# A change to a kernel

A Trainium2 kernel in raw Bass. Each change is traced through the code before it is run; then its result is given, and at the end why.

## The inputs

From the reference program:

~~~python
D_MODEL = 2048
BATCH = 1
SEQ = 256
DEPTH = 1
D_INNER_A = 3 * D_MODEL // 2
HEAD_DIM_A = 64
N_HEADS_A = D_INNER_A // HEAD_DIM_A
N_GROUPS_A = 8
HEADS_PER_GROUP = N_HEADS_A // N_GROUPS_A
D_STATE_A = 128
CONV_A = 4
CHUNK = 256
CONV_DIM_A = D_INNER_A + 2 * N_GROUPS_A * D_STATE_A
D_S5 = D_MODEL // 2
S5_GROUP = 16
N_GROUPS_S5 = D_S5 // S5_GROUP
S5_STATE = 64
D_FF = 256 * ((8 * D_MODEL // 3 + 255) // 256)
CONV_FFN = 3
EPS = 1e-6
DT_MIN = 1e-3
DT_MAX = 1e-1
EIG_MAX = -1e-4
IN_COLS = D_INNER_A + CONV_DIM_A + N_HEADS_A + D_S5 + 2 * D_MODEL
kernel_name = "hybrid_ssd_s5_gated_convffn"
~~~

The reference program's inputs, by name, type and shape:

~~~text
x: float32 [1, 256, 2048]
norm_mix_w: float32 [1, 2048]
w_in: float32 [1, 2048, 13360]
conv_a_w: float32 [1, 4, 5120]
conv_a_b: float32 [1, 5120]
dt_bias: float32 [1, 48]
a_log: float32 [1, 48]
d_a: float32 [1, 48]
norm_a_w: float32 [1, 3072]
w_proj_a: float32 [1, 3072, 2048]
s5_lam_re: float32 [1, 64, 64]
s5_lam_im: float32 [1, 64, 64]
s5_log_dt: float32 [1, 64]
s5_b_re: float32 [1, 64, 64, 16]
s5_b_im: float32 [1, 64, 64, 16]
s5_c_re: float32 [1, 64, 16, 64]
s5_c_im: float32 [1, 64, 16, 64]
s5_d: float32 [1, 1024]
w_s5_glu: float32 [1, 1024, 4096]
w_out: float32 [1, 2048, 2048]
norm_ffn_w: float32 [1, 2048]
w_up: float32 [1, 2048, 11264]
conv_ffn_w: float32 [1, 3, 11264]
conv_ffn_b: float32 [1, 11264]
w_down: float32 [1, 5632, 2048]
norm_final_w: float32 [2048]
~~~

## The kernel

This version passes the check below. Parts that the changes do not touch are left out, as marked.

~~~python
import math
from contextlib import ExitStack
import numpy as np
import concourse.bass as bass
from concourse import mybir
F32, F32R, I32 = mybir.dt.float32, mybir.dt.float32r, mybir.dt.int32
ALU, ACTF = mybir.AluOpType, mybir.ActivationFunctionType
ds = bass.ds
P = 128
L = 256
D_MODEL, D_INNER, D_S5, D_FF = 2048, 3072, 1024, 5632
HEADS, GROUPS = 48, 8
# ... lines 13 to 17 left out
KT = D_MODEL // P
S5T = 32
RING = 4
UNIT = 4 * 256
ML = L + P
# ... lines 23 to 34 stand in the diff
_at = 0
for _n, _w in (("norm_mix", 16), ("norm_ffn", 16), ("norm_final", 16), ("norm_a", 24), ("d_a", 24),
               ("conv_a_w", 160), ("conv_a_b", 40), ("conv_f_w", 264), ("conv_f_b", 88), ("s5_d", 8)):
    PARM[_n] = _at
    _at += _w
# ... lines 40 to 47 stand in the diff
class Tally:
    def __init__(self, eng, sem):
        self.eng, self.sem, self.n, self.i, self.per, self.start = eng, sem, 0, None, 0, 0
    def enter(self, i, per, first=0):
        self.i, self.per, self.first, self.start = i, per, first, self.n
    def leave(self, turns):
        assert self.n - self.start == self.per, f"{self.n - self.start} steps in a turn, not {self.per}"
        self.i, self.n = None, self.start + (turns - self.first) * self.per
    def begun(self, ins):
        ins.then_inc(self.sem, 1)
        self.n += 1
    def hold(self, but=0):
        n = self.n - but
        self.eng.wait_ge(self.sem, n if self.i is None else self.i * self.per + (n - self.first * self.per))
# ... lines 62 to 64 left out
def build_program(nc, a, out):
    ctx = ExitStack()
    with ctx:
        base = nc.sbuf_base + -nc.sbuf_base % 64
        room = nc.sbuf_usable_end - base
        K = 1024
        def at(name, shape, dt, off):
            size = 4 * math.prod(shape[1:])
            assert off + size <= room, (name, off, size, room)
            return nc.alloc_sbuf_tensor_at(name, shape, dt, offset=base + off)
        raw = at("raw", [P, RING, UNIT], F32, 0)
        whi = at("whi", [P, RING, UNIT], F32R, 16 * K)
        wlo = at("wlo", [P, RING, UNIT], F32R, 32 * K)
        act16 = at("act16", [P, KT, 2 * L], F32R, 48 * K)
# ... lines 79 to 82 left out
        ff = at("ff", [P, 60, 2 * L], F32R, 48 * K)
# ... lines 84 to 116 left out
        mask = at("mask", [P, ML], F32, W + 16896)
        mask_in = at("mask_in", [P, ML], F32, W + 18432)
        ident = at("ident", [P, P], F32, W + 19968)
        dtt = at("dtt", [P, 2, HEADS], F32, W + 20480)
        dtx, dte, dtd = (at(n, [P, P], F32, 126 * K + k * 512) for k, n in enumerate(("dtx", "dte", "dtd")))
# ... lines 122 to 127 stand in the diff
        hw = at("hw", [P, 2, L], F32, 189 * K)
        hsum = at("hsum", [P, 2, L], F32, C)
        fsum = at("fsum", [P, 2, 2, L], F32, C)
        tsum = at("tsum", [P, 2, L], F32, C + 2048)
        bst = at("bst", [P, L], F32, C + 2048)
# ... lines 133 to 135 left out
        sq = at("sq", [P, 2, L], F32, 185 * K)
# ... lines 137 to 139 left out
        ones = at("ones", [P, P], F32, C + 9856)
# ... lines 141 to 151 left out
        SUM_T, ROOT_T = psum[:, 4:6, 0:1], psum[:, 6, 0:L]
# ... lines 153 to 155 left out
        def sem(name):
            return ctx.enter_context(nc.semaphore(name))
        x_in, w_in = [[sem(f"{n}{k}") for k in range(4)] for n in ("x_in", "w_in")]
        parm_in, s5_in, h_in, out_done, scr_w = map(sem, ("parm_in", "s5_in", "h_in", "out_done", "scr_w"))
        dec_in = [sem("dec_in0"), sem("dec_in1")]
        hi_ready, lo_ready, unit_used, hsum_ready, sum_ready = map(
# ... lines 162 to 166 left out
        xsq_ready, sq_ready, sqacc_ready, ns_ready, rs_ready, v_ready, vhi_ready, vlo_ready = map(
# ... lines 168 to 170 left out
        wdt_in, wdt_ready, dts_ready, dt_half, dt_sum, dt_scaled = map(
            sem, ("wdt_in", "wdt_ready", "dts_ready", "dt_half", "dt_sum", "dt_scaled"))
        s5_square, s5_inv, s5p_ready, u_ready, iota_ready, angm_ready = map(
            sem, ("s5_square", "s5_inv", "s5p_ready", "u_ready", "iota_ready", "angm_ready"))
        ubs_ready, ncz_ready, bu_used, modulus_ready = map(
            sem, ("ubs_ready", "ncz_ready", "bu_used", "modulus_ready"))
        th_ready, sincos, bu_ready, ang_ready, tab_ready, x5_ready, y5_ready, cz_ready, y5_out, y5_gelu, y5_hi, y5_lo = map(
            sem, ("th_ready", "sincos", "bu_ready", "ang_ready", "tab_ready", "x5_ready", "y5_ready", "cz_ready",
                  "y5_out", "y5_gelu", "y5_hi", "y5_lo"))
        tap_ready = sem("tap_ready")
        z_done, conv_done, xbc_done, staged, cb_ready, xp_ready, scan_ready, exp_ready, m_ready, y_ready = map(
            sem, ("z_done", "conv_done", "xbc_done", "staged", "cb_ready", "xp_ready", "scan_ready", "exp_ready",
                  "m_ready", "y_ready"))
        half_hi, half_lo = sem("half_hi"), sem("half_lo")
        ns_free, late_sum, late_h = map(sem, ("ns_free", "late_sum", "late_h"))
        ident_ready, sum_t_ready, root_ready, inv_ready, row_ready = map(
            sem, ("ident_ready", "sum_t_ready", "root_ready", "inv_ready", "row_ready"))
        ysum_ready, yz_ready, ysq_ready, yns_ready, yrs_ready, yv_ready, yhi_ready, ylo_ready = map(
            sem, ("ysum_ready", "yz_ready", "ysq_ready", "yns_ready", "yrs_ready", "yv_ready", "yhi_ready", "ylo_ready"))
        ga_sig, gb_sig, glu_sig, m_sum, m_hi, m_lo, conv2_done, silu2_done, f_sum, f_hi, f_lo = map(
            sem, ("ga_sig", "gb_sig", "glu_sig", "m_sum", "m_hi", "m_lo", "conv2_done", "silu2_done", "f_sum",
# ... lines 192 to 204 stand in the diff
            return psum[:, b:b + 2, :]
        def merged(t, c):
            at_c = t % 2 * L
            return gates[:, t // 2 + 4 * c, :, at_c:at_c + L]
        @block.sync
        def _(sp):
            def up_write(c):
                sp.wait_ge(up_free, c + 1)
                for q in range(4):
                    sp.dma_start(blocks_at[:, :, q, :].rearrange("j p x -> p j x"),
                                 flat[32 * q:32 * q + 32, :, :, :, :].rearrange("p j s t b -> p j (s t b)")
                                 ).then_inc(up_written, 16)
            def up_fetch(c):
                sp.wait_ge(up_written, c * 64 + 64)
                sp.dma_start(quad[:, :, :, :, :].rearrange("p q s t b -> p (q s t b)"),
                             blocks_at.rearrange("j p q x -> (j p) (q x)")).then_inc(up_read, 16)
            for c in range(4):
                sp.dma_start(xin[:, 4 * c:4 * c + 4, :], a["x"][:, 4 * c:4 * c + 4, :]).then_inc(x_in[c], 16)
                sp.dma_start(raw[:, c, :], a["w_u"][c]).then_inc(w_in[c], 16)
# ... lines 224 to 231 left out
            for name in list(PHASES)[1:]:
                groups, quads, per = PHASES[name]
# ... lines 234 to 236 left out
                if name == "up":
                    w = a["w_up"].rearrange("(c g q) p (h n) -> c q h p g n", g=2, q=quads, h=2)
                    def up_units(i):
                        for j in range(4 * quads):
                            n, c, q, half = UNIT0[name] + j, j // (2 * quads), j % (2 * quads) // 2, j % 2
                            sp.wait_ge(lo_ready, i * (4 * quads) + (n - RING + 1))
                            sp.dma_start(raw[:, n % RING, :].rearrange("p (g n) -> p g n", g=2),
                                         w[ds(i * 2 + c, 1), q, half].rearrange("o p g n -> (o p) g n")
                                         ).then_inc(w_in[n % RING], 16)
# ... lines 246 to 254 left out
                    continue
                if name in TOKEN_MAJOR:
                    w = a["w_" + name].rearrange("(c g q) p (h n) -> c q h p g n", g=2, q=quads, h=2)
                    for j in range(groups * quads):
                        n, c, q, half = UNIT0[name] + j, j // (2 * quads), j % (2 * quads) // 2, j % 2
                        sp.wait_ge(lo_ready, n - RING + 1)
# ... lines 261 to 277 stand in the diff
                        n = UNIT0[name] + j
                        sp.wait_ge(lo_ready, i * (per * quads) + (n - RING + 1))
                        at_j = 4 + j if name == "u" else j
                        sp.dma_start(raw[:, n % RING, :],
                                     a["w_" + name][ds(i * (per * quads) + at_j, 1), :, :]
                                     .rearrange("o p n -> (o p) n")).then_inc(w_in[n % RING], 16)
                        if name == "u" and 2 <= j < 10:
                            if j == 2:
                                sp.wait_ge(const_ready, 3)
                            r, g = (j - 2) // 2, j % 2
                            row = 32 * r + 16 * g
                            sp.dma_start(bz[row:row + 16, :, 64 * g:64 * g + 64],
                                         a["s5_b"][2 * r + g]).then_inc(b0_in, 16)
            for c, (k0, k1) in list(enumerate(PIECES))[::2]:
                sp.wait_ge(v_ready, 4 + c + 1)
                sp.dma_start(out[:, k0:k1, :], vn[:, k0:k1, :]).then_inc(out_done, 16)
            sp.wait_ge(out_done, 16 * len(PIECES))
        @block.gpsimd
        def _(pool):
# ... lines 297 to 301 left out
            def load_b(blk):
                for r in range(4):
                    for g in range(2):
                        row = 32 * r + 16 * g
# ... lines 306 to 332 left out
            def mul(to, x, y, op=ALU.mult):
                step.done(G.tensor_tensor(to, x, y, op))
# ... lines 335 to 479 left out
        def _(act):
            step = Tally(act, act_step)
            fn = nc.scalar.activation
            def split_hi(n, ahead=0):
                s = n % RING
                act.wait_ge(w_in[s], ahead * (16 // RING) + 16 * (n // RING + 1))
                if n >= RING:
                    act.wait_ge(unit_used, ahead + (n - RING + 1))
                fn(whi[:, s, :], raw[:, s, :], ACTF.Copy).then_inc(hi_ready, 1)
            def take_hsum(g, end, gi=0, ui=0):
                act.wait_ge(unit_used, ui + end)
                if g:
                    act.wait_ge(sum_ready, gi + g)
                fn(hsum[:, :, :], sums(g, 1), ACTF.Copy).then_inc(hsum_ready, 1)
# ... lines 494 to 497 left out
            def phase(name):
                groups, quads, per = PHASES[name]
# ... lines 500 to 522 left out
            def group_hsum(name, i, r):
                _, per, quads, u0, g0 = phase(name)
# ... lines 525 to 562 left out
            def group_tap(name, i, r):
                _, per, quads, u0, g0 = phase(name)
# ... lines 565 to 576 left out
            def group_silu(name, i, r):
                _, per, quads, u0, g0 = phase(name)
# ... lines 579 to 601 left out
            def mixer_turn(name, i, blk, prev):
                _, per, quads, u0, g0 = phase(name)
                start = prev[0] == "u"
                for r in range(per):
# ... lines 606 to 608 left out
                    last = name == "bc" and i == 1 and r == per - 1
# ... lines 610 to 642 left out
            def gate_turn(i, prev, last=False):
                u0 = UNIT0["gate"] + i * 8
# ... lines 645 to 692 left out
            def proj_turn(c):
                u0 = UNIT0["proj"] + c * 12
# ... lines 695 to 719 left out
            def merged_hi(c):
                act.wait_ge(m_turned, c + 1)
                fn(act16[:, 2 * c:2 * c + 2, 0:L], MT[c % 2].rearrange("p (k n) -> p k n", k=2), ACTF.Copy
                   ).then_inc(m_hi, 1)
            def glu_turn(c):
                u0 = UNIT0["glu"] + c * 4
# ... lines 726 to 728 left out
                for j in range(4):
                    split_hi(u0 + j + RING)
                    if c and j == 2:
                        merged_hi(c - 1)
                glu_sigmoid(c)
            for c in range(8):
                glu_turn(c)
            def weighed_h_hi(g):
# ... lines 737 to 770 stand in the diff
                    act.wait_ge(up_written, c * 64)
                for t in range(2):
                    ins = fn(flat[:, :, :, t, :].rearrange("p j s b -> p s j b"),
                             chunk_banks("up", cc)[:, t, :].rearrange("p (s j b) -> p s j b", s=4, j=4), ACTF.Copy)
                ins.then_inc(up_free, 1)
# ... lines 776 to 778 left out
            def ff_hi(c, skip):
                act.wait_ge(f_sum, c + 1)
                fn(ff[:, ds(c * 2 + skip, 2), 0:L], fsum[:, :, 0, :], ACTF.Copy).then_inc(f_hi, 1)
            def up_step(j, moved=None, cc=0, gated=None, skip=0):
                if moved is not None and j == 1:
                    take_blocks(moved, cc)
                if gated is not None and j == 4:
                    ff_silu(gated)
                if gated is not None and j == 6:
                    ff_hi(gated, skip)
            def up_turn(i, cc, *steps):
                u0 = UNIT0["up"] + cc * 8
# ... lines 791 to 797 stand in the diff
            up_turn(0, 1, 0, 0)
            def up_pair(i, skip):
                up_turn(i, 0, i * 2 - 1, 1, i * 2 - 2, skip)
                up_turn(i, 1, i * 2, 0, i * 2 - 1, skip)
            up_pair(1, 0)
            with act.Fori(2, 5) as i:
                up_pair(i, 0)
            up_pair(5, KT)
            with act.Fori(6, N_UP // 2) as i:
                up_pair(i, KT)
            def up_end(j):
                if j < 8:
# ... lines 810 to 833 stand in the diff
                act.wait_ge(v_ready, 4 + c + 1)
                act.dma_start(out[:, k0:k1, :], vn[:, k0:k1, :]).then_inc(out_done, 16)
            act.wait_ge(out_done, 16 * len(PIECES))
        @block.vector
        def _(dve):
            step = Tally(dve, dve_step)
            V = nc.vector
            def split_lo(n, ahead=0):
                s = n % RING
                dve.wait_ge(hi_ready, ahead + (n + 1))
                V.tensor_tensor(wlo[:, s, :], raw[:, s, :], whi[:, s, :], ALU.subtract).then_inc(lo_ready, 1)
            def add_halves(to, g, gi=0):
                dve.wait_ge(hsum_ready, gi + (g + 1))
                V.tensor_tensor(to, sums(g, 0), hsum[:, :, :], ALU.add).then_inc(sum_ready, 1)
# ... lines 848 to 853 left out
            def mul(to, x, y, op=ALU.mult):
                step.done(V.tensor_tensor(to, x, y, op))
# ... lines 856 to 952 left out
            def phase(name):
                groups, quads, per = PHASES[name]
# ... lines 955 to 980 left out
            def conv_pair(to, tile, taps, w, b, ready, tap_done=False, frm=cpad, only=None):
                for k in only or range(taps - (2 if tap_done else 1), -1, -1):
                    off = 3 - (taps - 1) + k
                    for t in range(2):
                        src, q = frm[:, t, off:off + L], tile + t
# ... lines 986 to 999 left out
            def group_sums(name, i, r):
                _, per, quads, u0, g0 = phase(name)
# ... lines 1002 to 1007 left out
            def group_conv(name, i, r):
                _, per, quads, u0, g0 = phase(name)
# ... lines 1010 to 1028 left out
            def mixer_turn(name, i, blk, prev):
                _, per, quads, u0, g0 = phase(name)
                start = prev[0] == "u"
                for r in range(per):
# ... lines 1033 to 1035 left out
                    last = name == "bc" and i == 1 and r == per - 1
# ... lines 1037 to 1079 left out
            def gate_turn(i, prev, first_scan=False, next_scan=True):
                u0 = UNIT0["gate"] + i * 8
# ... lines 1082 to 1158 left out
            def proj_turn(c):
                u0 = UNIT0["proj"] + c * 12
# ... lines 1161 to 1176 left out
            def merge(c):
                val_gate = chunk_banks("glu", c).rearrange("p t (g v n) -> p t g v n", g=2, v=2)
                dve.wait_ge(glu_sig, c + 1)
                V.tensor_tensor(hsum[:, :, :].rearrange("p t (g n) -> p t g n", g=2), val_gate[:, :, :, 0, :],
                                tsum[:, :, :].rearrange("p t (g n) -> p t g n", g=2), ALU.mult).then_inc(glu_free, 1)
                dve.wait_ge(glu_free, c + 1)
# ... lines 1183 to 1185 left out
                V.tensor_tensor(merged(c, 0), merged(c, 0), hsum[:, :, :], ALU.add).then_inc(m_sum, 1)
            def merged_lo(c):
                dve.wait_ge(m_hi, c + 1)
                to = act16[:, 2 * c:2 * c + 2, :]
                V.tensor_tensor(to[:, :, L:2 * L], MT[c % 2].rearrange("p (k n) -> p k n", k=2), to[:, :, 0:L],
                                ALU.subtract).then_inc(m_lo, 1)
            def glu_turn(c):
                u0 = UNIT0["glu"] + c * 4
                for j in range(4):
                    split_lo(u0 + j + RING)
                    if c and j == 2:
                        merged_lo(c - 1)
                merge(c)
# ... lines 1199 to 1213 stand in the diff
                dve.wait_ge(hwhi_ready, g + 1)
# ... lines 1215 to 1221 stand in the diff
                    V.tensor_tensor(h[:, k, :], sums(g, 1)[:, t, :], h[:, k, :], ALU.add).then_inc(late_h, 1)
                else:
                    mul(h[:, k, :], sums(g, 1)[:, t, :], h[:, k, :], ALU.add)
                    dve.wait_ge(late_sum, 3)
                    for half in (slice(0, P), slice(P, L)):
# ... lines 1227 to 1265 stand in the diff
            def ff_lo(c, skip):
                dve.wait_ge(f_hi, c + 1)
                to = ff[:, ds(c * 2 + skip, 2), :]
                V.tensor_tensor(to[:, :, L:2 * L], fsum[:, :, 0, :], to[:, :, 0:L], ALU.subtract).then_inc(f_lo, 1)
                dve.wait_ge(f_lo, c + 1)
# ... lines 1271 to 1285 left out
            def up_step(j, turned=None, gated=None, skip=0):
# ... lines 1287 to 1292 left out
                if turned is not None and j == 6:
                    up_turned_back(turned)
                if turned is not None and j == 7:
                    up_scaled(turned)
            def up_turn(i, cc, *steps):
                u0 = UNIT0["up"] + cc * 8
# ... lines 1299 to 1304 stand in the diff
            def up_pair(i, skip):
                up_turn(i, 0, i * 2 - 1, i * 2 - 2, skip)
                up_turn(i, 1, i * 2, i * 2 - 1, skip)
            up_pair(1, 0)
            with dve.Fori(2, 5) as i:
# ... lines 1310 to 1313 left out
            with dve.Fori(6, N_UP // 2) as i:
                step.enter(i, 22, 6)
                up_pair(i, KT)
                step.leave(N_UP // 2)
            def up_end(j):
                if j < 8:
# ... lines 1320 to 1347 stand in the diff
            dve.wait_ge(row_ready, 1)
            for k0, k1 in PIECES:
                row = ROOT_T.rearrange("p (o n) -> p o n", o=1).to_broadcast([P, k1 - k0, L])
                V.tensor_tensor(vn[:, k0:k1, :], vn[:, k0:k1, :], row, ALU.mult).then_inc(v_ready, 1)
# ... lines 1352 to 1365 stand in the diff
                        pe.wait_ge(xwlo_ready, row + 1)
                        pe.wait_ge(half_lo if k < 2 else lo_ready, n + 1)
                    x = act[:, row + (KT if name == "down" and row >= KT else 0), :]
                    first, last = q == 0 and k == 0, q == quads - 1 and k == 3
                    tiles = range(2)
                    def cols(t):
                        return slice(k * L + t * P, k * L + t * P + P)
                    for t in tiles:
                        mm(psum[:, b + t, :], whi[:, s, cols(t)], x, start=first, stop=False)
                    for t in tiles:
                        ins = mm(psum[:, b + t, L:2 * L], wlo[:, s, cols(t)], x[:, 0:L], start=False, stop=last)
                ins.then_inc(unit_used, 1)
            def unit_tokens(name, c, j, act, i=0):
                n = UNIT0[name] + c * (2 * PHASES[name][1]) + j
                pe.wait_ge(lo_ready, i * 16 + (n + 1))
                if j == 0 and name == "up":
                    if isinstance(i, int):
# ... lines 1383 to 1388 stand in the diff
                        pe.wait_ge(sum_ready, GROUP0["gate"] - 1 + at_c)
                    for before, free in (("gate", gate_free), ("proj", proj_free), ("glu", glu_free)):
                        if CHUNK0[before] <= at_c - 2 < CHUNK0[before] + PHASES[before][0] // 2:
                            pe.wait_ge(free, at_c - 2 - CHUNK0[before] + 1)
                banks = chunk_banks(name, c)
# ... lines 1394 to 1401 stand in the diff
                ins.then_inc(unit_used, 1)
            def turn_merged(c):
                pe.wait_ge(identm_ready, 1)
                pe.wait_ge(m_sum, c + 1)
                if c >= 2:
                    pe.wait_ge(m_lo, c - 1)
                for k in range(2):
                    for t in range(2):
                        ins = nc.tensor.transpose(MT[c % 2][:, k * L + t * P:k * L + t * P + P],
                                                  merged(c, 0)[:, t, k * P:k * P + P], ident_m[:, :])
                ins.then_inc(m_turned, 1)
# ... lines 1413 to 1533 left out
            pe.wait_ge(y5_lo, 1)
            for c in range(8):
                for j in range(4):
                    unit_tokens("glu", c, j, yb_hl)
                    if c and j == 2:
# ... lines 1539 to 1545 stand in the diff
                    if t == 0:
                        pe.wait_ge(lo_ready, n + 1)
                    for k in range(4):
                        x, w = ff[:, 4 * q + k + KT, :], slice(k * L + t * P, k * L + t * P + P)
                        end = q == quads - 1 and k == 3
# ... lines 1551 to 1556 left out
                if t == 1:
                    for q in (quads - 2, quads - 1):
                        s = (UNIT0["down"] + (2 * per - 1) * quads + q) % RING
                        for k in range(4):
                            x, w = ff[:, 4 * q + k + KT, 0:L], slice(k * L + P, k * L + 2 * P)
# ... lines 1562 to 1604 stand in the diff
            for t in range(2):
                mm(SUM_T[:, t, :], sqacc[:, 0, t * P:t * P + P], ones[:, 0:1], start=True, stop=False)
            for t in range(2):
                pe.wait_ge(sq_ready, 17 + t)
                ins = mm(SUM_T[:, t, :], sq[:, 1, t * P:t * P + P], ones[:, 0:1], start=False, stop=True)
# ... lines 1610 to 1629 left out
def kernel(**inputs):
# ... lines 1631 to 1633 left out
    w_in = v["w_in"][0]
# ... lines 1635 to 1669 left out
~~~

## The check

Each version is built for the chip and then run in the instruction-level simulator with its race detector on. The run must end, and the outputs must be finite and agree with the reference within bounds. A version can fail by a data race, a semaphore race, a deadlock, NaN or inf, wrong values, a read of memory that it has not written, or a refusal by the build. The simulator fills memory that was never written with NaN and refuses most reads of bytes that still belong to an earlier tile.

## Change 1, to the kernel above

~~~diff
--- before.py
+++ after.py
@@ -23,12 +23,16 @@
 PHASES = {"u0": (1, 4, 1), "u": (3, 4, 3), "zx": (24, 4, 4), "bc": (8, 4, 4), "gate": (16, 4, 2),
           "proj": (8, 6, 2), "glu": (16, 2, 2), "out": (8, 4, 2), "up": (44, 4, 2), "down": (8, 11, 4)}
 TOKEN_MAJOR = ("gate", "proj", "glu", "up")
+MIXED = ("out", "down")
 UNIT0, GROUP0, CHUNK0, N_UNITS, N_ALL, N_CHUNKS = {}, {}, {}, 0, 0, 0
 for _n, (_g, _q, _b) in PHASES.items():
     UNIT0[_n], GROUP0[_n], CHUNK0[_n] = N_UNITS, N_ALL, N_CHUNKS
     N_UNITS += _g * _q
     if _n in TOKEN_MAJOR:
         N_CHUNKS += _g // 2
+    elif _n in MIXED:
+        N_CHUNKS += 3
+        N_ALL += 2
     else:
         N_ALL += _g
 PARM = {}
@@ -40,8 +44,6 @@
 N_PARM = _at
 PIECES = [(0, 1), (1, 2)] + [(k, k + 2) for k in range(2, KT, 2)]
 N_UP = PHASES["up"][0] // 2
-DOWN_ORDER = [(0, q) for q in range(10)] + [(1, q) for q in range(9)] + [(0, 10), (1, 9), (1, 10)]
-DOWN_ORDER += [(r, q) for r in (2, 3) for q in range(11)]
 LOG2E, LN2_HI, LN2_LO = 1.4426950408889634, 0.693359375, -2.12194440054690583e-4
 MAGIC = 12582912.0
 TWO_PI = 6.2831850
@@ -122,6 +124,10 @@
         dtw = at("dtw", [P, 3, P], F32, 152 * K)
         ncz = at("ncz", [P, 4, 32], F32, W + 20864)
         quad = at("quad", [P, 4, 4, 2, 32], F32, 185 * K - 64)
+        quad_out = at("quad_out", [P, 4, 2, 4, 32], F32, 112 * K)
+        turned_out = at("turned_out", [P, 4, L], F32, 116 * K)
+        quad_down = at("quad_down", [P, 4, 2, 4, 32], F32, 96 * K)
+        turned_down = at("turned_down", [P, 4, L], F32, 100 * K)
         flat = at("flat", [P, 4, 4, 2, 32], F32, 189 * K - 64)
         cpad4 = at("cpad4", [P, 4, L + 4], F32, 193 * K - 64)
         C = W + 21 * K
@@ -192,13 +198,17 @@
                   "f_hi", "f_lo"))
         up_free, up_turned, cpad4_ready = map(sem, ("up_free", "up_turned", "cpad4_ready"))
         up_written, up_read = map(sem, ("up_written", "up_read"))
+        out_free, out_turned, out_added, down_free, down_turned, down_added = map(
+            sem, ("out_free", "out_turned", "out_added", "down_free", "down_turned", "down_added"))
         gate_free, proj_free, glu_free, m_turned, identm_ready = map(
             sem, ("gate_free", "proj_free", "glu_free", "m_turned", "identm_ready"))
         block = ctx.enter_context(nc.Block())
         def col(name, n):
             return parm[:, ds(n + PARM[name], 1)]
+        def group_bank(g):
+            return 2 * ((g + (GROUP0["out"] <= g < GROUP0["down"])) % 2)
         def sums(g, half):
-            b = 2 * (g % 2)
+            b = group_bank(g)
             return psum[:, b:b + 2, half * L:half * L + L]
         def chunk_banks(name, c):
             b = 2 * ((CHUNK0[name] + c) % 2)
@@ -261,17 +271,20 @@
                         sp.dma_start(raw[:, n % RING, :].rearrange("p (g n) -> p g n", g=2), w[c, q, half]
                                      ).then_inc(w_in[n % RING], 16)
                     continue
-                if name == "down":
-                    for i in range(2):
-                        for j, (r, q) in enumerate(DOWN_ORDER):
-                            n = UNIT0[name] + 44 * i + j
-                            sp.wait_ge(lo_ready, n - RING + 1)
-                            sp.dma_start(raw[:, n % RING, :], a["w_down"][44 * i + r * 11 + q]
+                if name in MIXED:
+                    w = a["w_" + name].rearrange("(c g q) p (h n) -> c q h p g n", g=2, q=quads, h=2)
+                    for j in range(groups * quads):
+                        n, c, q, half = UNIT0[name] + j, j // (2 * quads), j % (2 * quads) // 2, j % 2
+                        sp.wait_ge(lo_ready, n - RING + 1)
+                        if c < 3:
+                            sp.dma_start(raw[:, n % RING, :].rearrange("p (g n) -> p g n", g=2), w[c, q, half]
                                          ).then_inc(w_in[n % RING], 16)
-                            if i == 0 and j in (2, 10):
-                                up_write(N_UP - 2 + j // 8)
-                            if i == 0 and j in (3, 11):
-                                up_fetch(N_UP - 2 + j // 8)
+                        else:
+                            sp.dma_start(raw[:, n % RING, :], a["w_" + name][j]).then_inc(w_in[n % RING], 16)
+                        if name == "down" and j in (2, 10):
+                            up_write(N_UP - 2 + j // 8)
+                        if name == "down" and j in (3, 11):
+                            up_fetch(N_UP - 2 + j // 8)
                     continue
                 with sp.Fori(0, groups // per) as i:
                     for j in range(per * quads):
@@ -737,34 +750,44 @@
                 act.wait_ge(hw_ready, g + 1)
                 act.nop(nofuse=True)
                 fn(nw[:, ds(g * 2, 2), 0:L], hw[:, :, :], ACTF.Copy).then_inc(hwhi_ready, 1)
-            def residual_phase(name, n, i, r, prev=None, last=False):
-                groups, quads, per = PHASES[name]
-                u0, g0 = UNIT0[name], GROUP0[name]
-                for j in range(quads):
-                    if not (last and r == per - 1 and j >= quads - RING):
-                        split_hi(u0 + r * quads + j + RING, i * (per * quads))
-                    if prev is not None and j == 1:
-                        weighed_h_hi(prev)
-                    if name == "out" and isinstance(i, int) and r == 0 and j == 1:
-                        merged_hi(7)
-                if last and r == per - 1:
-                    act.wait_ge(sqacc_ready, 17)
-                    for n, (t, at_t) in enumerate(((0, slice(0, L)), (1, slice(0, P)), (1, slice(P, L)))):
-                        act.wait_ge(late_h, n + 1)
-                        fn(sq[:, t, at_t], h[:, KT - 2 + t, at_t], ACTF.Square).then_inc(sq_ready, 1)
-                        if t == 0:
-                            fn(tsum[:, 0, 0:1], ones[:, 0:1], ACTF.Sqrt)
-                    return
-                take_hsum(g0 + r, u0 + (r + 1) * quads, i * per, i * (per * quads))
-                act.wait_ge(sum_ready, i * per + (g0 + r + 1))
-                act.wait_ge(sqacc_ready, i * per + (9 * n + r + 1))
-                fn(sq[:, :, :], h[:, ds(i * (2 * per) + 2 * r, 2), :], ACTF.Square).then_inc(sq_ready, 1)
-            residual_phase("out", 0, 0, 0)
-            residual_phase("out", 0, 0, 1, 0)
-            with act.Fori(1, 4) as i:
-                residual_phase("out", 0, i, 0, i * 2 - 1)
-                residual_phase("out", 0, i, 1, i * 2)
-            weighed_h_hi(7)
+            QUADRANTS = [(q, j) for q in range(4) for j in range(4)]
+            def quadrants(to, name, c, first, last, free):
+                if first == 0:
+                    act.wait_ge(unit_used, UNIT0[name] + (c + 1) * (2 * PHASES[name][1]))
+                sums_at = chunk_banks(name, c).rearrange("p t (s j b) -> p t s j b", s=4, j=4)
+                for q, j in QUADRANTS[first:last]:
+                    ins = fn(to[32 * j:32 * j + 32, :, :, q, :].rearrange("p s t b -> p t s b"),
+                             sums_at[32 * q:32 * q + 32, :, :, j, :], ACTF.Copy)
+                if last == 16:
+                    ins.then_inc(free, 1)
+            def squares_of(pair, nth):
+                act.wait_ge(sqacc_ready, nth)
+                fn(sq[:, :, :], h[:, 2 * pair:2 * pair + 2, :], ACTF.Square).then_inc(sq_ready, 1)
+            def out_tail(s):
+                his = {15: 0, 17: 1, 23: 2, 25: 3, 31: 4, 33: 5, 35: 6, 36: 7}
+                if s in his:
+                    weighed_h_hi(his[s])
+                after = {15: (0, 1), 21: (1, 2), 23: (2, 3), 29: (3, 4), 30: (6, 5), 31: (4, 6), 33: (5, 7), 34: (7, 8)}
+                if s in after:
+                    pair, nth = after[s]
+                    if pair < 6:
+                        act.wait_ge(out_added, pair // 2 + 1)
+                    else:
+                        act.wait_ge(sum_ready, GROUP0["out"] + (pair - 5))
+                    squares_of(pair, nth)
+            for s in range(32):
+                split_hi(UNIT0["out"] + s + RING)
+                if s == 1:
+                    merged_hi(7)
+                c, j = s // 8 - 1, s % 8
+                parts = (0, 6, 12, 16) if c == 2 else (0, 3, 6, 9, 12, 16)
+                if c >= 0 and j < len(parts) - 1:
+                    if c and j == 0:
+                        act.wait_ge(out_turned, c)
+                    quadrants(quad_out, "out", c, parts[j], parts[j + 1], out_free)
+                out_tail(s)
+                if s in (27, 31):
+                    take_hsum(GROUP0["out"] + s // 4 - 6, UNIT0["out"] + s + 1)
             def take_blocks(c, cc):
                 act.wait_ge(unit_used, c * 8 + (UNIT0["up"] + 8))
                 if not (isinstance(c, int) and c == 0):
@@ -791,7 +814,9 @@
                 for j in range(8):
                     split_hi(u0 + j + RING, i * 16)
                     up_step(j, *steps)
-                    if isinstance(i, int) and i == 0 and cc == 0 and j == 5:
+                    if isinstance(i, int) and i == 0 and cc == 0:
+                        out_tail(32 + j)
+                    if isinstance(i, int) and i == 0 and cc == 1 and j == 0:
                         act.wait_ge(ns_ready, 2)
                         root(D_MODEL, rs_ready, GROUPS + 2)
             up_turn(0, 0)
@@ -810,24 +835,30 @@
                     up_step(j, N_UP - 1, 1, N_UP - 2, KT)
                 else:
                     up_step(j - 8, None, 0, N_UP - 1, KT)
-            def residual(i, r, end):
-                g0, u0 = GROUP0["down"], UNIT0["down"]
-                take_hsum(g0 + r, u0 + end, i * 4, i * 44)
-                act.wait_ge(sum_ready, i * 4 + (g0 + r + 1))
-                act.wait_ge(sqacc_ready, i * 4 + (9 + r + 1))
-                fn(sq[:, :, :], h[:, ds(i * 8 + 2 * r, 2), :], ACTF.Square).then_inc(sq_ready, 1)
-            def down_start(i):
-                for j in range(22):
-                    split_hi(UNIT0["down"] + j + RING, i * 44)
-                    if i == 0 and j < 16:
-                        up_end(j)
-                    if j == 19:
-                        residual(i, 0, 20)
-                residual(i, 1, 22)
-            for i in range(2):
-                down_start(i)
-                for r in (2, 3):
-                    residual_phase("down", 1, i, r, last=i == 1)
+            for s in range(88):
+                if s < 88 - RING:
+                    split_hi(UNIT0["down"] + s + RING)
+                if s < 16:
+                    up_end(s)
+                c, j = s // 22 - 1, s % 22
+                if c >= 0 and j < 7:
+                    parts = (0, 3, 6, 8, 10, 12, 14, 16)
+                    if c and j == 0:
+                        act.wait_ge(down_turned, c)
+                    quadrants(quad_down, "down", c, parts[j], parts[j + 1], down_free)
+                if c >= 0 and j in (9, 10):
+                    act.wait_ge(down_added, c + 1)
+                    squares_of(2 * c + j - 9, 9 + 2 * c + j - 8)
+                if s == 76:
+                    take_hsum(GROUP0["down"], UNIT0["down"] + 77)
+                    act.wait_ge(sum_ready, GROUP0["down"] + 1)
+                    squares_of(6, 16)
+            act.wait_ge(sqacc_ready, 17)
+            for n, (t, at_t) in enumerate(((0, slice(0, L)), (1, slice(0, P)), (1, slice(P, L)))):
+                act.wait_ge(late_h, n + 1)
+                fn(sq[:, t, at_t], h[:, KT - 2 + t, at_t], ACTF.Square).then_inc(sq_ready, 1)
+                if t == 0:
+                    fn(tsum[:, 0, 0:1], ones[:, 0:1], ACTF.Sqrt)
             act.wait_ge(sum_t_ready, 1)
             fn(rcol[:, :, :], SUM_T, ACTF.Sqrt, bias=EPS, scale=1.0 / D_MODEL).then_inc(root_ready, 1)
             for c, (k0, k1) in list(enumerate(PIECES))[1::2]:
@@ -1199,15 +1230,21 @@
             for c in range(8):
                 glu_turn(c)
             def weigh_h(g):
-                if not (isinstance(g, int) and g == 0):
+                if g:
                     dve.wait_ge(hwlo_ready, g)
-                dve.wait_ge(sum_ready, g + (GROUP0["out"] + 1))
+                if g < 6:
+                    dve.wait_ge(out_added, g // 2 + 1)
+                else:
+                    dve.wait_ge(sum_ready, GROUP0["out"] + (g - 5))
                 for t in range(2):
                     ins = V.tensor_scalar(hw[:, t, :], h[:, ds(g * 2 + t, 1), :].rearrange("p o n -> p (o n)"),
                                           col("norm_ffn", g * 2 + t), None, ALU.mult)
                 ins.then_inc(hw_ready, 1)
             def weigh_out(g):
-                dve.wait_ge(sum_ready, g + (GROUP0["down"] + 1))
+                if g < 6:
+                    dve.wait_ge(down_added, g // 2 + 1)
+                else:
+                    dve.wait_ge(sum_ready, GROUP0["down"] + (g - 5))
                 for k in (2 * g, 2 * g + 1):
                     step.begun(V.tensor_scalar(vn[:, k, :], h[:, k, :], col("norm_final", k), None, ALU.mult))
             def weighed_h_lo(g):
@@ -1215,7 +1252,7 @@
                 to = nw[:, ds(g * 2, 2), :]
                 V.tensor_tensor(to[:, :, L:2 * L], hw[:, :, :], to[:, :, 0:L], ALU.subtract).then_inc(hwlo_ready, 1)
             def late_adds(t):
-                g, k = GROUP0["down"] + 7, KT - 2 + t
+                g, k = GROUP0["down"] + 1, KT - 2 + t
                 dve.wait_ge(late_sum, t + 1)
                 mul(h[:, k, :], sums(g, 0)[:, t, :], h[:, k, :], ALU.add)
                 if t == 0:
@@ -1227,39 +1264,42 @@
                         V.tensor_tensor(h[:, k, half], LAST[:, half], h[:, k, half], ALU.add).then_inc(late_h, 1)
                 dve.wait_ge(late_h, 2 * t + 1)
                 step.begun(V.tensor_scalar(vn[:, k, :], h[:, k, :], col("norm_final", k), None, ALU.mult))
-            def residual_phase(name, i, r, prev=None, last=False):
-                groups, quads, per = PHASES[name]
-                u0, g0 = UNIT0[name], GROUP0[name]
-                for j in range(quads):
-                    if not (last and r == per - 1 and j >= quads - RING):
-                        split_lo(u0 + r * quads + j + RING, i * (per * quads))
-                    if prev is not None and j == 0:
-                        if name == "out":
-                            weigh_h(prev)
-                        else:
-                            weigh_out(prev)
-                    if prev is not None and j == 2 and name == "out":
-                        weighed_h_lo(prev)
-                    if name == "out" and isinstance(i, int) and r == 0 and j == 0:
-                        merged_lo(7)
-                if last and r == per - 1:
-                    for t in range(2):
-                        late_adds(t)
-                    return
-                hg = h[:, ds(i * (2 * per) + 2 * r, 2), :]
+            def turn_chunk(c, quad, to, free, turned, added):
+                dve.wait_ge(free, c + 1)
+                if c:
+                    dve.wait_ge(added, c)
+                V.transpose(to[:, :, :], quad[:, :, :, :, :].rearrange("p s t q b -> p s (t q b)")
+                            ).then_inc(turned, 1)
+            def add_chunk(c, to, turned, added):
+                hg = h[:, 4 * c:4 * c + 4, :]
                 dve.wait_ge(h_in, 16)
-                dve.wait_ge(hsum_ready, i * per + (g0 + r + 1))
+                dve.wait_ge(turned, c + 1)
+                V.tensor_tensor(hg, to[:, :, :], hg, ALU.add).then_inc(added, 1)
+            def residual(name, r):
+                g = GROUP0[name] + (r - 6)
+                hg = h[:, 2 * r:2 * r + 2, :]
+                dve.wait_ge(hsum_ready, g + 1)
                 mul(hg, hg, hsum[:, :, :], ALU.add)
-                V.tensor_tensor(hg, sums(g0 + r, 0), hg, ALU.add).then_inc(sum_ready, 1)
-            residual_phase("out", 0, 0)
-            residual_phase("out", 0, 1, 0)
-            with dve.Fori(1, 4) as i:
-                step.enter(i, 2, 1)
-                residual_phase("out", i, 0, i * 2 - 1)
-                residual_phase("out", i, 1, i * 2)
-                step.leave(4)
-            weigh_h(7)
-            weighed_h_lo(7)
+                V.tensor_tensor(hg, sums(g, 0), hg, ALU.add).then_inc(sum_ready, 1)
+            def out_tail(s):
+                los = {16: 0, 18: 1, 24: 2, 26: 3, 32: 4, 34: 5, 35: 6, 36: 7}
+                if s in los:
+                    weighed_h_lo(los[s])
+                weighed = {14: 0, 16: 1, 22: 2, 24: 3, 30: 4, 32: 5, 34: 6, 35: 7}
+                if s in weighed:
+                    weigh_h(weighed[s])
+            for s in range(32):
+                split_lo(UNIT0["out"] + s + RING)
+                if s == 0:
+                    merged_lo(7)
+                c, j = s // 8 - 1, s % 8
+                if c >= 0 and j == 5:
+                    turn_chunk(c, quad_out, turned_out, out_free, out_turned, out_added)
+                if c >= 0 and j == 6:
+                    add_chunk(c, turned_out, out_turned, out_added)
+                out_tail(s)
+                if s in (27, 31):
+                    residual("out", s // 4)
             def ff_product(c):
                 dve.wait_ge(silu2_done, c + 1)
                 V.tensor_tensor(fsum[:, :, 0, :], fsum[:, :, 0, :], fsum[:, :, 1, :], ALU.mult).then_inc(f_sum, 1)
@@ -1299,6 +1339,8 @@
                 for j in range(8):
                     split_lo(u0 + j + RING, i * 16)
                     up_step(j, *steps)
+                    if isinstance(i, int) and i == 0 and cc == 0:
+                        out_tail(32 + j)
             dve.wait_ge(cpad4_ready, 1)
             up_turn(0, 0)
             up_turn(0, 1, 0)
@@ -1320,28 +1362,24 @@
                     up_step(j, N_UP - 1, N_UP - 2, KT)
                 else:
                     up_step(j - 8, None, N_UP - 1, KT)
-            def residual(i, r):
-                g = GROUP0["down"] + r
-                hg = h[:, ds(i * 8 + 2 * r, 2), :]
-                dve.wait_ge(hsum_ready, i * 4 + (g + 1))
-                mul(hg, hg, hsum[:, :, :], ALU.add)
-                V.tensor_tensor(hg, sums(g, 0), hg, ALU.add).then_inc(sum_ready, 1)
-            def down_start(i):
-                for j in range(22):
-                    split_lo(UNIT0["down"] + j + RING, i * 44)
-                    if i and j == 0:
-                        weigh_out(3)
-                    if i == 0 and j < 16:
-                        up_end(j)
-                    if j == 19:
-                        residual(i, 0)
-                    if j == 20:
-                        weigh_out(i * 4)
-                residual(i, 1)
-            for i in range(2):
-                down_start(i)
-                for r in (2, 3):
-                    residual_phase("down", i, r, prev=i * 4 + r - 1, last=i == 1)
+            for s in range(88):
+                if s < 88 - RING:
+                    split_lo(UNIT0["down"] + s + RING)
+                if s < 16:
+                    up_end(s)
+                c, j = s // 22 - 1, s % 22
+                if c >= 0 and j == 7:
+                    turn_chunk(c, quad_down, turned_down, down_free, down_turned, down_added)
+                    add_chunk(c, turned_down, down_turned, down_added)
+                if c >= 0 and j == 8:
+                    weigh_out(2 * c)
+                    weigh_out(2 * c + 1)
+                if s == 76:
+                    residual("down", 6)
+                if s == 77:
+                    weigh_out(6)
+            late_adds(0)
+            late_adds(1)
             dve.wait_ge(root_ready, 1)
             V.reciprocal(rcol[:, :, :], rcol[:, :, :]).then_inc(inv_ready, 1)
             step.hold()
@@ -1352,14 +1390,16 @@
         @block.tensor
         def _(pe):
             mm = nc.tensor.matmul
-            def unit(name, r, q, act, i=0, at_j=None):
+            def unit(name, r, q, act, i=0):
                 groups, quads, per = PHASES[name]
-                n, g = UNIT0[name] + (r * quads + q if at_j is None else at_j), GROUP0[name] + r
+                n, g = UNIT0[name] + r * quads + q, GROUP0[name] + (r - 6 if name in MIXED else r)
                 if name != "u0":
                     pe.wait_ge(lo_ready, i * (per * quads) + (n + 1))
-                if q == 0 and g + (i * per if isinstance(i, int) else 0) >= 2:
+                if q == 0 and name in MIXED:
+                    pe.wait_ge(out_free if name == "out" else down_free, r - 4)
+                elif q == 0 and g + (i * per if isinstance(i, int) else 0) >= 2:
                     pe.wait_ge(sum_ready, i * per + (g - 1))
-                s, b = n % RING, 2 * (g % 2)
+                s, b = n % RING, group_bank(g)
                 for k in range(4):
                     row = 4 * q + k
                     if name == "u0":
@@ -1383,6 +1423,13 @@
                         pe.wait_ge(sum_ready, GROUP0["down"] - 1 + c)
                     else:
                         pe.wait_ge(up_free, i * 2 + (c - 1))
+                elif j == 0 and name == "down":
+                    if c < 2:
+                        pe.wait_ge(up_free, N_UP - 1 + c)
+                    else:
+                        pe.wait_ge(down_free, c - 1)
+                elif j == 0 and name == "out" and c == 2:
+                    pe.wait_ge(out_free, 1)
                 elif j == 0:
                     at_c = CHUNK0[name] + c
                     if at_c < 2:
@@ -1394,8 +1441,10 @@
                 last = j == 2 * PHASES[name][1] - 1
                 high, low = (w[:, n % RING, :].rearrange("p (g k n) -> p k g n", g=2, k=2) for w in (whi, wlo))
                 for k in range(2):
+                    row = 2 * j + k
+                    row += KT if name == "down" and row >= KT else 0
                     for t in range(2):
-                        x_hi, x_lo = (act[:, 2 * j + k, off + t * P:off + t * P + P] for off in (0, L))
+                        x_hi, x_lo = (act[:, row, off + t * P:off + t * P + P] for off in (0, L))
                         mm(banks[:, t, :], x_hi, high[:, k], start=j == 0 and k == 0, stop=False)
                         mm(banks[:, t, :], x_hi, low[:, k], start=False, stop=False)
                         ins = mm(banks[:, t, :], x_lo, high[:, k], start=False, stop=last and k == 1)
@@ -1539,7 +1588,7 @@
                         turn_merged(c - 1)
             def late_tile(t):
                 _, quads, per = PHASES["down"]
-                b = 2 * ((GROUP0["down"] + 2 * per - 1) % 2) + t
+                b = group_bank(GROUP0["down"] + 1) + t
                 for q in (quads - 2, quads - 1):
                     n = UNIT0["down"] + (2 * per - 1) * quads + q
                     s = n % RING
@@ -1562,43 +1611,36 @@
                             ins = mm(LAST, whi[:, s, w], x, start=q == quads - 2 and k == 0,
                                      stop=q == quads - 1 and k == 3)
                     ins.then_inc(late_sum, 1)
-            def plain_turn(name, i, src, ready=None, need=None):
-                groups, quads, per = PHASES[name]
-                for r in range(per):
-                    for q in range(quads):
-                        if ready is not None and r == 0:
-                            pe.wait_ge(ready, need(q))
-                        if ready is not None and q == 0:
-                            pe.wait_ge(glu_free, 7 + r)
-                        unit(name, r, q, src, i)
-                        if ready is not None and r == 0 and q == 1:
-                            turn_merged(7)
-            def down_turn(i):
-                for j, (r, q) in enumerate(DOWN_ORDER):
-                    if i == 1 and r == 3 and q >= 9:
-                        continue
-                    if i == 0 and q == 0 and r < 2:
-                        pe.wait_ge(up_free, N_UP - 1 + r)
-                    if i == 0 and r == 0:
-                        pe.wait_ge(f_lo, 2 * q + 2)
-                    unit("down", r, q, ff, i, j)
-            plain_turn("out", 0, act16, m_lo, lambda q: 2 * q + 2)
-            with pe.Fori(1, 4) as i:
-                plain_turn("out", i, act16)
+            for c in range(3):
+                for j in range(8):
+                    if c == 0:
+                        pe.wait_ge(m_lo, j + 1)
+                    unit_tokens("out", c, j, act16)
+                    if c == 0 and j == 1:
+                        turn_merged(7)
+            for r in (6, 7):
+                for q in range(4):
+                    unit("out", r, q, act16)
             for c in range(2):
                 for j in range(8):
                     if c == 0:
                         pe.wait_ge(hwlo_ready, j + 1)
                     unit_tokens("up", c, j, nw)
-                    if c == 0 and j == 4:
+                    if c == 0 and j == 7:
                         pe.wait_ge(sqacc_ready, 9)
                         ones_sum([sqacc[:, k, :] for k in range(2)]).then_inc(ns_ready, 1)
             with pe.Fori(1, N_UP // 2) as i:
                 for c in range(2):
                     for j in range(8):
                         unit_tokens("up", c, j, nw, i)
-            down_turn(0)
-            down_turn(1)
+            for c in range(3):
+                for j in range(22):
+                    if c == 0:
+                        pe.wait_ge(f_lo, j + 1)
+                    unit_tokens("down", c, j, ff)
+            for r in (6, 7):
+                for q in range(11 if r == 6 else 9):
+                    unit("down", r, q, ff)
             late_tile(0)
             late_tile(1)
             pe.wait_ge(sqacc_ready, 19)
~~~

### Trace

1. Diff in order.
 - Tables: `out` and `down` become MIXED, each with 3 chunks and 2 groups. `DOWN_ORDER` goes.
 - SBUF: `quad_out` 112K, `turned_out` 116K, `quad_down` 96K, `turned_down` 100K, each 4 KiB.
 - Six new semaphores, and `group_bank`.
 - SP: weight views for chunks 0 to 2, plain units for groups 6 and 7.
 - ACT: `quadrants`, `squares_of`, `out_tail`, two flat loops; `root` moves to the second up turn.
 - DVE: `turn_chunk`, `add_chunk`, `residual`, its own `out_tail`.
 - PE: new waits, the row shift for `down`, `late_tile` bank, new loops.

2. Tables. Groups before `out`: 1+3+24+8 = 36, so `GROUP0["out"]`=36 and `GROUP0["down"]`=38. Chunks: gate 8, proj 4, glu 8, so `out` starts at 20, `up` at 23, `down` at 45. Out chunks use banks 0, 2, 0. `group_bank(36)` = 2 and `group_bank(37)` = 0. Up chunks start at bank 2. Down chunks use 2, 0, 2; groups 38 and 39 use 0 and 2.

3. Is every bank pair free before PE restarts it?
 - Out c=0: at_c=20, 18 lies in glu, wait `glu_free` 7. c=1: `glu_free` 8. c=2: `out_free` 1.
 - r=6 (bank 2) waits `out_free` 2, r=7 (bank 0) waits 3.
 - Up c=0 waits `sum_ready` 37, the end of group 36 in bank 2; c=1 waits 38.
 - Down c=0 waits `up_free` 21, the release of up chunk 20 (bank 2); c=1 waits 22 for chunk 21 (bank 0); c=2 waits `down_free` 1; r=6 waits 2, r=7 waits 3.
 
 Each wait names the previous owner of the same bank. `late_tile` and `late_adds` both use group 39, bank 2. No collision.

4. Weight order and rows. Unit j of a chunk is q=j//2, half=j%2, so its k tiles are 4q+2·half+{0,1} = 2j+k, matching `row = 2 * j + k`. For down, row 15 stays and row 16 becomes 32, last 43 becomes 59, inside 60. `ff_hi` writes `c*2+skip` with skip KT from chunk 8, the same map. SP plain units use index j, 24 for out r=6 and 66 for down r=6. PE waits `m_lo` j+1, `hwlo_ready` j+1 and `f_lo` j+1, the producers of exactly rows 2j, 2j+1.

5. Does the quadrant copy transpose correctly? PSUM partition 32q+r is a token, column (s, j, b) a feature. ACT places it at partition 32j+r, position (s, t, q, b). DVE's 32×32 block transpose gives partition 32j+b, column t·128+32q+r, which is h's layout: feature on the partition, tile s, token along the row. All 16 (q, j) pairs are covered by parts ending in 16. Starts are multiples of 32 on both sides, and the ACT reads PSUM as fp32; legal. The Trainium skill, in "VectorE: DVE Perf Modes", says the DVE transposes in 32×32 blocks only, which is what this uses.

6. Reuse of quad and turned buffers. ACT before c=1: `out_turned` 1, so quad has been read. DVE before turn c: `added` c, so turned has been read. ACT starts with `unit_used` UNIT0+8(c+1). `free` is attached to the sixteenth copy; the "PSUM" page calls the ScalarE queue strict FIFO and says engine-attached updates fire at completion. Down has the same structure with 22 units.

7. Out timetable as a deadlock test. ACT frees chunks at s=12, 20, 26; PE needs them at units 16, 24, 28. DVE turns at 13, 21, 29 and adds at 14, 22, 30.
 - DVE s=14 weighs 0, ACT 15 takes hi(0), DVE 16 takes lo(0) and weighs 1, ACT 17, DVE 18.
 - Middle: DVE 22 weighs 2, ACT 23, DVE 24.
 - End: DVE 30 weighs 4, ACT 31, DVE 32 lo(4), ACT 33, DVE 34 lo(5), ACT 35 hi(6), DVE 35 lo(6) and weighs 7, ACT 36, DVE 36.
 
 PE up unit 4 needs `hwlo_ready` 5 from DVE 32. ACT 36 splits up unit 8, needing up unit 4 finished: available. ACT 37 needs unit 5, with lo(5) from DVE 34. No cycle.

8. Squares. Out nth runs 1 to 8: pair 6 at s=30 needs `sum_ready` 37 (DVE 27), pair 4 at 31 needs `out_added` 3 (DVE 30), pair 7 at 34 needs 38 (DVE 31). Down nth: 10, 11, 12, 13, 14, 15, then 16, then the wait for 17. `sq_ready` totals 8+7+3 = 18, matching PE's `17 + t`. `ones_sum` waits 9. The Pool consumer is left out and unchanged in count.

9. Moved region hazards. `hw` at 189K shares bytes with `flat`: `take_blocks(0)` waits `unit_used` for up unit 7, which waited `hwlo_ready` 8; closed. `sq` at 185K shares with `quad`, filled by `up_fetch`: ACT passes `ns_ready` 2 before `take_blocks(0)`, and that comes after `sqacc_ready` 9; closed. First `sq` write in down follows `down_added` 1, behind the last DVE read of `quad` at s=14.

10. New buffers against others. `ff` rows 16 to 31 are 80K to 112K, never used by down; `quad_down` and `turned_down` (96K to 104K) lie there, and PE's up reads of `nw` ended before `unit_used` of down chunk 0. `quad_out` and `turned_out` are ff rows 32 to 35, first written by `ff_hi` at up chunk 8. What else held 112K to 120K before `out` is not printed; `merged` and glu operands are finished by out unit 7, which the copy waits for.

11. Down tail. ACT s=76 takes hsum after unit 76, `unit_used`+77, and `sum_ready` 38; DVE residual raises it to 39, and `weigh_out(6)` waits 39. Splits stop at 84 of 88, with 4 ahead: 88 units. SP `up_write(20)` at j=2 needs `up_free` 21, given in the last up turn. `merged_hi(7)` at s=1 needs `turn_merged(7)` after unit 1; PE unit 2 needs `m_lo` 3 only. Good.

12. Could the DVE wait on `cpad4_ready` before up turn 0 now block, since squares 7 and 8 moved past it? The Pool lines that raise it are left out; nothing printed ties it to the squares.

13. Forecast: the printed counts, banks and maps all close. The riskiest new access is ACT's write of `quad_out` over reused SBUF, closed by its `unit_used` wait and `out_turned`. Residual doubt lies in the unprinted Pool order and buffer addresses.

Verdict before the run: it passes the check (chance of passing: 77 in 100).

### Result

The version passed the check. It also gave the right result on a Trainium2 chip.

## Why change 1 passed

A near version deadlocked:

~~~text
DeadlockException: Deadlock detected!
simulate(): machine quiescent with 48 timeline(s) still parked — deadlock:
  core 0 I-11554: parked on SemWait { wait: SyncWait { sync_type: semaphore, id: 220, ant_name: Some("out_free"), wait_mode: sem_ge_imm, wait_value: Some(3), wait_reg: None }, receive_overhead_ns: 29 }
  core 0 I-11572
~~~

From that version to this one:

~~~diff
--- before.py
+++ after.py
@@ -781,6 +781,6 @@
                     merged_hi(7)
                 c, j = s // 8 - 1, s % 8
-                if c >= 0 and j < 5:
-                    parts = (0, 3, 6, 9, 12, 16)
+                parts = (0, 6, 12, 16) if c == 2 else (0, 3, 6, 9, 12, 16)
+                if c >= 0 and j < len(parts) - 1:
                     if c and j == 0:
                         act.wait_ge(out_turned, c)
~~~

The easiest place to break is the release of out chunk 2 in ACT's in-order stream. `split_hi(UNIT0["out"] + s + RING)` waits until `unit_used` counts out unit s as finished, so any copy placed in turn s comes after unit s. Units 28 to 31 are group r=7. Its first unit waits `pe.wait_ge(out_free ..., r - 4)`, value 3, because chunk 2 and that group share bank 0. The third `out_free` must therefore be raised before ACT's split in turn 28.

Here `parts = (0, 6, 12, 16) if c == 2` ends the copies in turn 26, and unit 28 can start. Chunks 0 and 1 keep five portions and release in turns 12 and 20, before units 16 and 24.

The near version used five portions for chunk 2 too, so the release came in turn 28, behind a split that needs unit 28. That unit needs the release: a cycle on every schedule. The message names a wait on `out_free` with value 3, which is this PE wait. The partner I-11572 is printed without its semaphore; it is likely on that chain. The deciding rule, a release must precede the wait that depends on it in one in-order queue, follows from the code; the "PSUM" page gives strict FIFO for ScalarE.

The trace in hindsight. The forecast was right. Step 7 decided it: "ACT frees chunks at s=12, 20, 26; PE needs them at units 16, 24, 28" is correct, and it applies the split rule explicitly only to up units. It does not state that turn 28 would be too late for chunk 2. Step 9 is false in "the last DVE read of `quad` at s=14": the last printed call of `up_turned_back` is at s=6, as `up_step(j - 8, None, N_UP - 1, KT)` passes no turned chunk; its body is left out. Its ordering conclusion stands. Steps 8, 10 and 12 rested partly on left-out Pool lines or addresses. The passing run settles the `cpad4_ready` doubt and shows no checker fault from the 112K to 120K reuse.

To carry over. When bank evacuation is spread over turns of an in-order engine, compare the turn of the last portion with the first unit that waits for the bank, counting the unit that each turn's own split already waits for.
